# A change to a kernel

A Trainium2 kernel in Tile. Each change is traced through the code before it is run; then its result is given, and at the end why.

## The inputs

From the reference program:

~~~python
D_MODEL = 1024
BATCH = 1
SEQ = 2048
DEPTH = 1
DEC_BATCH = 8
DEC_SEQ = 1
PAST_LEN = 2048
PAGE_SIZE = 128
N_META = 16
BLOCK = 128
HEAD_DIM = 64
SSD_WIDTH = 3 * D_MODEL // 8
SSD_HEADS = SSD_WIDTH // HEAD_DIM
SSD_GROUPS = 2
SSD_STATE = 128
SSD_CONV = 4
SSD_XBC = SSD_WIDTH + 2 * SSD_GROUPS * SSD_STATE
SB_WIDTH = 3 * D_MODEL // 8
SB_HEADS = SB_WIDTH // HEAD_DIM
SB_BIAS_INIT = -6.0
RG_WIDTH = D_MODEL // 4
RG_BLOCKS = 4
RG_BLOCK_DIM = RG_WIDTH // RG_BLOCKS
RG_CONV = 4
RG_C = 8.0
MIX_WIDTH = SSD_WIDTH + SB_WIDTH + RG_WIDTH
IN_COLS = 2 * SSD_WIDTH + 2 * SSD_GROUPS * SSD_STATE + SSD_HEADS + 3 * SB_WIDTH + 2 * RG_WIDTH
D_FF = 2816
FFN_CONV = 3
EPS = 1e-6
kernel_name = 'hymba_ssd_stickbreak_rglru_convffn_step'
_first_inputs = setup_inputs
_narrow_inputs = setup_inputs
~~~

The reference program's inputs, by name, type and shape:

~~~text
x_prompt: float32 [1, 2048, 1024]
x_sample: float32 [8, 1, 1024]
cache_k: float32 [1, 160, 128, 6, 64]
cache_v: float32 [1, 160, 128, 6, 64]
page_table: int32 [8, 16]
state_ssm: float32 [1, 8, 6, 64, 128]
state_ssm_conv: float32 [1, 8, 3, 896]
state_rg: float32 [1, 8, 256]
state_rg_conv: float32 [1, 8, 3, 256]
state_ffn_conv: float32 [1, 8, 2, 2816]
meta_tokens: float32 [16, 1024]
norm1: float32 [1, 1024]
w_in: float32 [1, 1024, 2950]
ssd_conv_w: float32 [1, 4, 896]
ssd_conv_b: float32 [1, 896]
ssd_dt_bias: float32 [1, 6]
ssd_a_log: float32 [1, 6]
ssd_d: float32 [1, 6]
ssd_norm: float32 [1, 384]
q_norm: float32 [1, 64]
k_norm: float32 [1, 64]
sb_bias: float32 [1, 6]
sb_out_norm: float32 [1, 384]
rg_conv_w: float32 [1, 4, 256]
rg_conv_b: float32 [1, 256]
rg_wa: float32 [1, 4, 64, 64]
rg_ba: float32 [1, 4, 64]
rg_wx: float32 [1, 4, 64, 64]
rg_bx: float32 [1, 4, 64]
rg_lambda: float32 [1, 256]
rg_out_norm: float32 [1, 256]
w_out: float32 [1, 1024, 1024]
norm2: float32 [1, 1024]
w_up: float32 [1, 1024, 5632]
ffn_conv_w: float32 [1, 3, 2816]
ffn_conv_b: float32 [1, 2816]
w_down: float32 [1, 2816, 1024]
~~~

## The kernel

This version passes the check below. Parts that the changes do not touch are left out, as marked.

~~~python
from contextlib import ExitStack
import concourse.bass as bass
import concourse.tile as tile
from concourse import mybir
from concourse.bass import ds
from concourse.masks import make_identity
F32 = mybir.dt.float32
F32R = mybir.dt.float32r
I32 = mybir.dt.int32
BF16 = mybir.dt.bfloat16
AF = mybir.ActivationFunctionType
ALU = mybir.AluOpType
AX = mybir.AxisListType
PSUM = bass.MemoryType.PSUM
DRAM = bass.MemoryType.DRAM
D = 1024
NK = 8
T = 2064
NMETA = 16
NQ = 4
CH = 512
TAIL = 16
SOFF = 32
SMALL = 40
SCOL = CH + TAIL
WL = SCOL + 8
H = 6
HD = 64
NF = 22
EPS = 1e-6
NPAGE = 16
PACK = 2 * NK + 16 + 4 * H + 512 + 7 * 5 + 2 * 5 + NF * 4
C_ERF = 0.044715
C_TANH = 0.7978845608028654
def build(tc, a, o):
    nc = tc.nc
    ctx = ExitStack()
    with ctx:
        cp = ctx.enter_context(tc.tile_pool(name="cp", bufs=1))
        wp = ctx.enter_context(tc.tile_pool(name="wp", bufs=1))
        tp = ctx.enter_context(tc.tile_pool(name="tp", bufs=1))
        pm = ctx.enter_context(tc.tile_pool(name="pm", bufs=1, space=PSUM))
        dp = ctx.enter_context(tc.tile_pool(name="dp", bufs=1, space=DRAM))
        N = dict(
            t=6, xk=3, rb=2, hl=2, sz=6, R=2, ah_=3, al_=2, b4=3, su=5, lq=3, lk=2, lv=2, pg=3, pu=3, msm=8, ssm=10, dsm=11, mr=2, sr=4,
            dr=4, pr=2, ah=3, w=7, mm=3, mp=1, z=1, tr=1, acc=1, sd=1,
        )
        cur = ["m"]
        done = set()
        st = {}
        P = {}
        cnt = [0]
        def mk(pool, shape, dt, tag, bufs):
            cnt[0] += 1
            t = pool.tile(list(shape), dt, tag=tag, name=f"{tag}_{cnt[0]}", bufs=bufs)
            return t
        def const(shape, dt, tag):
            return mk(cp, shape, dt, tag, 1)
        def ps(tag):
            return mk(pm, [128, 512], F32, tag, N[tag])
        def mps():
            st["mps"] = i = st.get("mps", -1) + 1
            if "late" in st:
                return ps(("mm", "z", "mm", "sd", "mm", "tr", "mp", "acc")[i % 8])
            return ps("mp" if i % 4 == 3 and "fp" not in done else "mm")
        def two(a_, b_, free):
            st[a_] = 1 - st.get(a_, 1)
            return ps(b_ if st[a_] and free in done else a_)
        def zps():
            return two("z", "sd", ("ssd", 3))
        def trps():
            return two("tr", "mp", "fp")
        def tmp(tag="t"):
            return mk(tp, [128, WL + 3], F32, tag, N[tag])
        def hl():
            return mk(P["ph"], [128, WL], F32R, "hl", N["hl"])
        def sd(tag, dt=F32):
            if cur[0] == "p":
                return mk(P["ph"], [128, 516], dt, "pu", N["pu"])
            if cur[0] == "d":
                return mk(P["ap"], [128, 384], dt, "su", N["su"])
            return mk(P["ap"], [128, 516 if tag == "R" else 512], dt, tag, N[tag])
        def sm():
            k = cur[0] + "sm"
            return mk(tp, [128, 32], F32, k, N[k])
        def sr(n=30):
            k = cur[0] + "r"
            return mk(tp, [128, n], F32, f"{k}{n}", N[k] * (2 if n == 30 else 1))
        def ld(tag):
            return mk(P["ap"], [128, 512], F32R, tag, N[tag])
        def pg():
            return mk(P["ph"], [128, 384], F32, "pg", N["pg"])
        def b3(shape, dt=F32):
            return mk(P["ap"], shape, dt, "b4", N["b4"])
# ... lines 95 to 100 left out
        def direct(src, shape, tag):
            t = const(shape, F32, tag)
            nc.scalar.dma_start(t, src)
            return t
        def dram(shape, tag):
            return mk(dp, shape, F32, tag, 1)
        def rows(t):
            return 128 if t < 4 else SMALL
        def ntok(c):
            return CH if c < 3 else WL
        def ntile(c):
            return 4 if c < 3 else 5
# ... lines 113 to 125 left out
        def pieces(c):
            return [(0, CH)] if c < 3 else [(0, WL // 2), (WL // 2, WL // 2)]
        def rounded(hi, x, pool=False):
            if pool:
                nc.gpsimd.tensor_tensor(hi, x, zcol[:x.shape[0]].to_broadcast(list(x.shape)), ALU.add)
            else:
                nc.scalar.copy(hi, x)
        def ffn_plan(c):
# ... lines 134 to 139 left out
            for g in groups:
                for j, f in enumerate(g):
                    for half in range(2):
                        yield "up", f, half
                        for _ in range({2: (2, 0), 4: (1, 1)}[m][half] if j == 0 else 2 if j == 1 and half == 0 else 0):
                            if downs:
                                yield downs.pop(0)
                assert not downs
                downs = [("down", g, i) for i in range(len(g))]
            yield from downs
# ... lines 150 to 166 left out
            def part(name, *i, shape=(128, NK, 128)):
                src = a[name]
                for j in i:
                    src = src[j]
                return (name, *i), src, list(shape)
            def quarter(name, n, q):
                return part(name, q, shape=(128, 2, n))
# ... lines 174 to 202 left out
        def wbuf(dt):
            return mk(wp, [128, 1024], dt, "w", N["w"])
        def fetch():
# ... lines 206 to 210 left out
            if key[0] == "seven":
                _, i, f, nm = key
                if nm == "a11":
                    for x in ((i, f), (1 - i, f + 2 * i)):
                        if x[1] < NF and ("raw", *x) not in st:
                            st["raw", *x] = [mk(P["lp"], [128, 1024], F32, "raw", 4) for _ in range(2)]
                            for j, t in enumerate(st["raw", *x]):
# ... lines 218 to 243 left out
        def sums(i, f, nm):
            r0, r1 = st["raw", i, f]
            s_ = st["sums", i, f] = st.get(("sums", i, f), {})
            def new(k, x, y, op):
                s_[k] = mk(P["ph"], [128, 516], F32, "pu", N["pu"])[:, :512]
                nc.gpsimd.tensor_tensor(s_[k], x, y, op)
# ... lines 250 to 261 left out
        def split_part():
            if raws:
                raw, two_, key, shape, n = raws.pop(0)
                if key[0] == "seven" and two_ is None:
                    two_ = sums(*key[1:])
                if two_ is None:
                    two_ = hi, lo = wbuf(F32R), wbuf(F32R)
                    st["nw"] = nw = st.get("nw", 0) + 1
                    far = key[0] in ("w_out", "w_up", "w_down")
                    rounded(hi[:, :n], raw[:, :n], nw > 2 and not far)
                    (nc.gpsimd if far else nc.vector).tensor_tensor(lo[:, :n], raw[:, :n], hi[:, :n].bitcast(F32), ALU.subtract)
                    kept[key] = dram([2, 128, n], "ws" + "_".join(map(str, key)))
# ... lines 274 to 277 left out
        def wpart():
            while len(parts) < 2 and raws:
                split_part()
            return parts.pop(0)
        def evac(out, p, rb=None):
            if rb is not None:
                nc.vector.tensor_tensor(out, p, rb, ALU.mult)
            else:
                nc.scalar.copy(out, p)
        def rstd(ss, n, count, tag="rs"):
            r = ss.shape[0]
            v = sr()
            nc.vector.tensor_scalar(v[:r, :n], ss, 1.0 / count, EPS, ALU.mult, ALU.add)
            w = sr()
            nc.gpsimd.tensor_tensor(w[:r, :n], v[:r, :n], mhalf[:r, :n], ALU.pow)
            return w[:r, :n]
        def rms_T(sq, c, mat, count):
            rb = tmp("rb")
            for c0, n in pieces(c):
                p = mps()
                for i, x in enumerate(sq):
                    nc.tensor.matmul(p[:, :n], mat, x[:, c0:c0 + n], start=(i == 0), stop=(i == len(sq) - 1))
                nc.scalar.activation(rb[:, c0:c0 + n], p[:, :n], AF.Ln, scale=1.0 / count, bias=eps)
            st["rms"] = nc.scalar.activation(rb[:, :ntok(c)], rb[:, :ntok(c)], AF.Exp, scale=-0.5)
            return rb
# ... lines 303 to 316 left out
        def split(hi, lo, x):
            rounded(hi, x)
            nc.vector.tensor_tensor(lo, x, hi.bitcast(F32), ALU.subtract)
        def split_gain(hi, lo, x, g):
            r = nc.scalar.activation(hi, x, AF.Copy, scale=g)
            nc.vector.scalar_tensor_tensor(lo, x, g, hi.bitcast(F32), ALU.mult, ALU.subtract)
            return r
        def new_hx(pool=None):
            pool = pool or cp
            w = WL if pool is cp else CH
            return (mk(pool, [128, NK, w], F32R, "hxh", 1), mk(pool, [128, NK, w], F32R, "hxl", 1))
        def rms_rows(x, r, n):
            sq = sd("R").bitcast(BF16)
            ss = sr(1)
            nc.scalar.activation(sq[:r, :n], x, AF.Square, accum_out=ss[:r])
            return rstd(ss[:r], 1, n)
# ... lines 333 to 345 left out
        def lin_N(n, hx, c, out, ts=range(4)):
            pt = [mps() for t in ts]
            for q in range(4):
                wh, wl = wpart()
                for i, t in enumerate(ts):
                    r = rows(t)
                    x = [h[:, :, t * 128:t * 128 + r] for h in hx] if t < 4 else st["hsm"]
                    for k in range(2):
                        kk = 2 * q + k
                        for j, (h_, w_) in enumerate(((x[0], wh), (x[0], wl), (x[1], wh))):
                            nc.tensor.matmul(pt[i][:r, :n], h_[:, kk, :], w_[:, k, :],
                                             start=(kk == 0 and j == 0), stop=(kk == NK - 1 and j == 2))
                if q == 3:
                    for i, t in enumerate(ts):
# ... lines 360 to 381 left out
        def softplus_into(out, x, r, n, sign=1.0):
            l = log1p_exp_neg_abs(x, r, n)
            m = sm()
            nc.vector.tensor_scalar(m[:r, :n], x, sign, 0.0, ALU.mult, ALU.max)
            nc.vector.tensor_tensor(out, m[:r, :n], l[:r, :n], ALU.add)
        def samp_state(name, nb, taps):
            n = nb * (taps - 1) * 8
            v = mk(P["ph"], [128, n], F32, f"{name}0", 1).rearrange("p (b k s) -> p b k s", b=nb, s=8)
            w = mk(P["ph"], [128, nb * 8], F32, f"{name}1", 1).rearrange("p (b s) -> p b s", s=8)
            nc.sync.dma_start(v, a[name])
            return v, w
        def samp_out(dst, v, w, taps):
            nc.sync.dma_start(dst[:, :, 0:taps - 2, :], v[:, :, 1:taps - 1, :])
            nc.sync.dma_start(dst[:, :, taps - 2, :], w)
        def conv(outs, c, wts, j, hs, taps, samp, nsamp, rb=None, buf=None):
            W = ntok(c)
# ... lines 398 to 402 left out
            for p, c0, n in outs:
                evac(buf[:, nh + c0:nh + c0 + n], p[:, :n], None if rb is None else rb[:, c0:c0 + n])
                if rb is None:
                    nc.scalar.activation(acc[:, c0:c0 + n], p[:, :n], AF.Identity,
                                         bias=wts[:, j, taps:taps + 1], scale=wts[:, j, taps - 1:taps])
            if rb is not None:
                nc.scalar.activation(acc[:, :W], buf[:, nh:nh + W], AF.Identity,
                                     bias=wts[:, j, taps:taps + 1], scale=wts[:, j, taps - 1:taps])
# ... lines 411 to 420 left out
        def norm1(c):
            W = ntok(c)
# ... lines 423 to 461 left out
        def norm_late(c):
            W, xs = ntok(c), st["xs"]
            sq = tmp("rb")
            for k, x in enumerate(xs):
                s2 = sq if k == 0 else tmp("xk")
                st["x0"] = nc.scalar.activation(s2[:, :W], x[:, :W], AF.Square)
                if k:
                    nc.vector.tensor_tensor(sq[:, :W], sq[:, :W], s2[:, :W], ALU.add)
            st[c, "rb"] = rms_T([sq], c, ones, D)
            st["x0"] = st["rms"]
        def x_load(x, c, k):
            nc.sync.dma_start(x[:, :CH], a["xT"][:, k, c * CH:(c + 1) * CH])
            if c == 3:
                nc.sync.dma_start(x[:, CH:WL], a["xs24T"][:, k, :])
        def scaled(out, x, g, rb, W):
            nc.vector.scalar_tensor_tensor(out[:, :W], x[:, :W], g, rb[:, :W], ALU.mult, ALU.mult)
        def inproj(c):
            hx = st[c, "hx"]
            W = ntok(c)
            posts = []
            for which in ("q", "k"):
                qcs, todo = [], []
                r3 = []
                for b in range(3):
                    w = wpart()
                    qc = tmp()
                    todo.append((qc, lin_T(w, hx, c), b))
                    if c == 0 and which == "q" and b < 2:
                        if b == 0:
                            yield 5.2
                            continue
                        norm_late(c)
                    rb = st.get((c, "rb"))
                    for q, outs, _ in todo:
                        for p, c0, n in outs:
# ... lines 497 to 506 left out
            for b, q in enumerate(qcs):
                squares(q, b, c, r3)
            if rb is not None:
                rsn = const([128, 4], F32, "rsn")
                p = mps()
# ... lines 512 to 522 left out
            def out_v(t, p):
                r = rows(t)
                v = tmp("t" if t < 4 else "xk")
                nc.scalar.activation(v[:r, :384], p[:r, :384], AF.Copy, scale=1.0 if rb is None else rsn[:, t:t + 1])
                ts.append((t, v))
            def out_z(t, p):
                r = rows(t)
                s = tmp()
                rs = 1.0 if rb is None else rsn[:, t:t + 1]
                nc.scalar.activation(s[:r, :384], p[:r, :384], AF.Sigmoid, scale=rs)
                nc.vector.scalar_tensor_tensor(st[c, "dtr"][:r, t, :], p[:r, 384:390], rs, dtb[:r], ALU.mult, ALU.add)
                nc.vector.scalar_tensor_tensor(s[:r, :384], p[:r, :384], rs, s[:r, :384], ALU.mult, ALU.mult)
                nc.sync.dma_start(zds[c][t], s[:r, :384])
# ... lines 536 to 549 left out
            for j in range(7):
# ... lines 551 to 555 left out
                nc.vector.tensor_tensor(s[:, :W], acc[:, :W], s[:, :W], ALU.mult)
                nc.sync.dma_start(xbd[c][j], s[:, :W])
                yield 5.2
                yield next(few, 0.0)
                if c == 3 and j == 3:
                    yield from post_v(ts, c)
                if j == 0:
                    st["rgl"]()
                    yield 2.0
                if j == 1:
                    yield from rglru_out(c)
                for _ in range(3):
                    yield next(nxt, 0.0)
            if c == 3:
                samp_out(o["sconvs"], scv, nscv, 4)
                nc.sync.dma_start(o["nsconv"], hist)
            done.add(("in", c))
        def none(*_):
            yield 0.0
        def squares(qc, b, c, r3):
            if not r3:
                r3.append(mk(P["ph"], [128, 3, WL], F32, "r3", 1))
            nc.scalar.activation(r3[0][:, b, :ntok(c)], qc[:, :ntok(c)], AF.Square)
        def sums_qk(qc, b, c, r3):
            W = ntok(c)
            r3 = r3[0]
            sq = r3[:, b, :]
            for c0, n in pieces(c):
                p = mps()
                nc.tensor.matmul(p[:, :n], pair, sq[:, c0:c0 + n], start=True, stop=True)
                st["sum"] = nc.scalar.activation(r3[:, b, c0:c0 + n], p[:, :n], AF.Identity, scale=1.0 / HD, bias=eps)
            yield 0.9
        def post_qk(qcs, c, which, r3):
            W = ntok(c)
# ... lines 590 to 612 left out
        def post_v(ts, c):
            for t, vn in ts:
                r = rows(t)
                out_rows(o["nv"], o["vs"], vn, c, t)
                vh = mk(P["ph"], [128, 768], F32R, "vh", 2).rearrange("p (h d) -> p h d", h=H)
                vv = vn[:r, :384].rearrange("p (h d) -> p h d", h=H)
                split(vh[:r, :, 0:64], vh[:r, :, 64:128], vv)
                if t < 4:
                    nc.sync.dma_start(vts[c][t * 128:(t + 1) * 128], vh.bitcast(F32))
                else:
                    nc.sync.dma_start(vtt, vh[:TAIL].bitcast(F32))
                yield 0.25
        def out_rows(dst, dsts, src, c, t):
            if t < 4:
                r0 = c * CH + t * 128
                nc.sync.dma_start(dst[r0:r0 + 128, :], src[:, :384])
            else:
                nc.sync.dma_start(dst[T - TAIL:T, :], src[:TAIL, :384])
                nc.sync.dma_start(dsts, src[SOFF:SOFF + 8, :384])
        def rglru(hx, c):
            W = ntok(c)
            rb = st.get((c, "rb"))
            if c == 3:
                srv, nsrv = samp_state("s_rg_conv", 2, 4)
# ... lines 637 to 644 left out
            for j in range(2):
                w = wpart()
                outs = lin_T(w, hx, c)
                xc = conv(outs, c, rw, j, rhist, 4, srv, nsrv, st.get((c, "rb")))
                yield 5.2
                yield next(st['few'], 0.0)
# ... lines 651 to 657 left out
                for p, c0, n in outs:
                    evac(gr[:, c0:c0 + n], p[:, :n], None if rb is None else rb[:, c0:c0 + n])
                    if rb is None:
                        nc.scalar.activation(sq[:, c0:c0 + n], p[:, :n], AF.Square)
                if rb is not None:
                    nc.gpsimd.tensor_tensor(sq[:, :W], gr[:, :W], gr[:, :W], ALU.mult)
                yT.append(sq)
# ... lines 665 to 667 left out
            def last():
                if todo:
                    todo()
                if c == 3:
                    nc.sync.dma_start(o["nrg"], rgst)
                    nc.sync.dma_start(o["nrgconv"], rhist)
                    nc.sync.dma_start(o["rgs"], nsrg)
                    samp_out(o["rgconvs"], srv, nsrv, 4)
            st["rgl"] = last
        def rglru_gates(xc, j, c, srg, nsrg, gr, sq):
            W = ntok(c)
# ... lines 679 to 713 left out
        def rglru_out(c):
            W = ntok(c)
            yT = st["yT"]
            sq = [mk(P["ph"], [128, WL], F32R, "hl", N["hl"]).bitcast(F32) for j in range(2)]
            for j in range(2):
                nc.scalar.activation(sq[j][:, :W], yT[j][:, :W], AF.Square)
            rb = rms_T(sq, c, ones, 256)
            for j in range(2):
                scaled(yT[j], yT[j], grg[:, j:j + 1], rb, W)
                nc.sync.dma_start(mixT[c][:, 6 + j, :], yT[j][:, :W])
            yield 1.0
        def mix_store(y, r, c, t, b0, g):
            p = ps("sd" if cur[0] == "d" else "tr")
            for b in range(3):
                nc.tensor.transpose(p[:, b * 128:b * 128 + r], y[:r, b * 128:(b + 1) * 128], ident[:r, :r])
            m = sd("al_")
            mv = m[:, :384].rearrange("p (b t) -> p b t", b=3)[:, :, :r]
            nc.vector.tensor_tensor(mv, p[:, :384].rearrange("p (b t) -> p b t", b=3)[:, :, :r],
                                    g[:, :, None].to_broadcast([128, 3, r]), ALU.mult)
            for c0, r0, n in ((t * 128, 0, 128),) if t < 4 else ((CH, 0, TAIL), (SCOL, SOFF, 8)):
                nc.sync.dma_start(mixT[c][:, b0:b0 + 3, c0:c0 + n], mv[:, :, r0:r0 + n])
        def ssd(c):
            W = ntok(c)
            nt_ = ntile(c)
            dtr, zs = st[c, "dtr"], st[c, "zs"]
            n = nt_ * H
            dt = mk(cp, [128, 5, H], F32, "dt", 1)
            dta = mk(cp, [128, 5, H], F32, "dta", 1)
            softplus_into(dt[:, :nt_, :].rearrange("p t h -> p (t h)"), dtr[:, :nt_, :].rearrange("p t h -> p (t h)"),
                          128, n)
            nc.vector.tensor_tensor(dta[:, :nt_, :], dt[:, :nt_, :], av[:, None, :].to_broadcast([128, nt_, H]), ALU.mult)
            yield 3.0
            for t in range(nt_):
                r = 128 if t < 4 else TAIL
                p = ps("sd")
                with tc.issue_after(st["pe"].ins):
                    nc.tensor.matmul(p[:H, :r], dta[:r, t, :], umask[:r, :r], start=True, stop=True)
                ct = sd("")
                nc.vector.tensor_copy(ct[:H, :r], p[:H, :r])
                nc.sync.dma_start(cts[c][t, :, :r], ct[:H, :r])
            yield 1.0
            for t in range(nt_):
                r = 128 if t < 4 else TAIL
                s0 = t * 128
                xbc = b3([128, 7, 128])
                if t == 4:
                    nc.vector.memset(xbc[:, :, TAIL:SOFF], 0.0)
                for c0, r0, n in ((s0, 0, 128),) if t < 4 else ((CH, 0, TAIL), (SCOL, SOFF, 8)):
                    nc.sync.dma_start(xbc[:, :, r0:r0 + n], xbd[c][:, :, c0:c0 + n].rearrange("j p t -> p j t"))
                sl = slice(0, r)
                cc = sm()
                p1 = ps("sd")
                nc.tensor.matmul(p1[:r, 0:H], umask[:r, :r], dta[:r, t, :], start=True, stop=True)
                nc.vector.tensor_copy(cc[:r, :H], p1[:r, 0:H])
                E = b3([128, 780])
                nc.vector.tensor_scalar(E[:r, 768:774], cc[:r, :H], -1.0, None, ALU.mult)
                Eh = E[:, :768].rearrange("p (h t) -> p h t", h=H)
                nc.sync.dma_start(Eh[:, :, :r], cts[c][t, :, :r].partition_broadcast(128))
                nc.vector.tensor_scalar(E[:, 774:780].rearrange("p (h o) -> p h o", o=1), Eh[:, :, r - 1:r], -1.0, None, ALU.mult)
                for h in range(H):
                    nc.scalar.activation(Eh[:r, h, :r], Eh[:r, h, :r], AF.Relu, bias=cc[:r, h:h + 1], scale=-1.0)
                if r == 128:
                    nc.scalar.activation(E, E, AF.Exp, scale=-1.0)
                else:
                    ev = E[:r, :768].rearrange("p (h t) -> p h t", h=H)[:, :, :r]
                    nc.scalar.activation(ev, ev, AF.Exp, scale=-1.0)
                    nc.scalar.activation(E[:r, 768:774], E[:r, 768:774], AF.Exp, scale=-1.0)
                    nc.scalar.activation(E[:, 774:780], E[:, 774:780], AF.Exp, scale=-1.0)
                Ev = E[:r, :768].rearrange("p (h t) -> p h t", h=H)[:, :, :r]
                ecum = E[:r, 768:774]
                px = ps("sd")
                for b in range(3):
                    nc.tensor.transpose(px[:r, b * 128:(b + 1) * 128], xbc[:, b, sl], ident)
                pxv = px[:r, :384].rearrange("p (h d) -> p h d", h=H)
                xdt = sd("sz")
                xdv = xdt[:r, :384].rearrange("p (h d) -> p h d", h=H)
                nc.vector.tensor_tensor(xdv, pxv, dt[:r, t, :, None].to_broadcast([r, H, HD]), ALU.mult)
                xD = sd("sz")
                xDv = xD[:r, :384].rearrange("p (h d) -> p h d", h=H)
                nc.vector.tensor_tensor(xDv, pxv, dv[:r, :, None].to_broadcast([r, H, HD]), ALU.mult)
                xe = sd("al_")
                xev = xe[:r, :384].rearrange("p (h d) -> p h d", h=H)
                nc.gpsimd.tensor_tensor(xev, xdv, Ev[:, :, r - 1:r].to_broadcast([r, H, HD]), ALU.mult)
                pb = ps("sd")
                for b in range(2):
                    nc.tensor.transpose(pb[:r, b * 128:(b + 1) * 128], xbc[:, 3 + b, sl], ident)
                bn = sd("ah_")
                nc.scalar.copy(bn[:r, :256], pb[:r, :256])
                pc = ps("sd")
                for g in range(2):
                    nc.tensor.matmul(pc[:r, g * 128:g * 128 + r], xbc[:, 3 + g, sl], xbc[:, 5 + g, sl], start=True, stop=True)
                cb = sd("R")
                cbv = cb[:r, :256].rearrange("p (g t) -> p g t", g=2)[:, :, :r]
                nc.vector.tensor_tensor(cbv, pc[:r, :256].rearrange("p (g t) -> p g t", g=2)[:, :, :r],
                                        umask[:r, None, :r].to_broadcast([r, 2, r]), ALU.mult)
                w = b3([128, H, 128])
                for g in range(2):
                    nc.vector.tensor_tensor(w[:r, g * 3:g * 3 + 3, :r], Ev[:, g * 3:g * 3 + 3, :],
                                            cbv[:, g:g + 1, :].to_broadcast([r, 3, r]), ALU.mult)
                yield 2.0
                hst = sst["h"]
                pi = ps("sd")
                for g in range(2):
                    nc.tensor.matmul(pi[:r, g * 192:(g + 1) * 192], xbc[:, 5 + g, sl], hst[:, g * 192:(g + 1) * 192],
                                     start=True, stop=True)
                y = sd("sz")
                if t == 4:
                    nc.vector.memset(y[:SMALL, :384], 0.0)
                yv = y[:r, :384].rearrange("p (h d) -> p h d", h=H)
                nc.vector.tensor_tensor(yv, pi[:r, :384].rearrange("p (h d) -> p h d", h=H),
                                        ecum[:, :, None].to_broadcast([r, H, HD]), ALU.mult)
                py = ps("sd")
                for h in range(H):
                    nc.tensor.matmul(py[:r, h * 64:(h + 1) * 64], w[:r, h, :r], xdt[:r, h * 64:(h + 1) * 64],
                                     start=True, stop=True)
                nc.vector.tensor_tensor(y[:r, :384], y[:r, :384], py[:r, :384], ALU.add)
                pst = ps("sd")
                for g in range(2):
                    nc.tensor.matmul(pst[:, g * 192:(g + 1) * 192], bn[:r, g * 128:(g + 1) * 128],
                                     xe[:r, g * 192:(g + 1) * 192], start=True, stop=True)
                hn = mk(cp, [128, 384], F32, "hst", 2)
                nc.vector.tensor_tensor(hn.rearrange("p (h d) -> p h d", h=H), hst.rearrange("p (h d) -> p h d", h=H),
                                        E[:, 774:780, None].to_broadcast([128, H, HD]), ALU.mult)
                nc.vector.tensor_tensor(hn, hn, pst[:, :384], ALU.add)
                sst["h"] = hn
                nc.gpsimd.tensor_tensor(y[:r, :384], y[:r, :384], xD[:r, :384], ALU.add)
                if t == 4:
                    nc.sync.dma_start(o["nssm"], hn)
                    yield from ssd_sample(y, xbc, dt, dta)
                    r = SMALL
                zt = sd("al_")
                nc.sync.dma_start(zt[:r, :384], zs[t][:r])
                nc.vector.tensor_tensor(y[:r, :384], y[:r, :384], zt[:r, :384], ALU.mult)
                rs = rms_rows(y[:r, :384], r, 384)
                nc.scalar.activation(y[:r, :384], y[:r, :384], AF.Copy, scale=rs)
                mix_store(y, r, c, t, 0, gssd)
                yield 2.0
        def ssd_sample(y, xbc, dt, dta):
            sl = slice(SOFF, SOFF + 8)
            pick = ident[0:SMALL, SOFF:SMALL]
            pd = ps("sd")
            for q, src in enumerate((dt, dta)):
                for b in range(3):
                    e = sd("R")[:, :128]
                    nc.vector.tensor_copy(e[:SMALL].rearrange("p (j d) -> p j d", j=2),
                                          src[:SMALL, 4, 2 * b:2 * b + 2, None].to_broadcast([SMALL, 2, HD]))
                    nc.tensor.matmul(pd[:, (q * 3 + b) * 8:(q * 3 + b) * 8 + 8], e[:SMALL], pick, start=True, stop=True)
            dts = mk(tp, [128, 3, 8], F32, "dts", 1)
            eas = mk(tp, [128, 3, 8], F32, "eas", 1)
            nc.vector.tensor_tensor(dts, pd[:, 0:24].rearrange("p (b s) -> p b s", b=3), xbc[:, 0:3, sl], ALU.mult)
            nc.scalar.activation(eas, pd[:, 24:48].rearrange("p (b s) -> p b s", b=3), AF.Exp)
            ys = mk(tp, [128, 3, SMALL], F32, "ysT", 1)
            nc.vector.memset(ys, 0.0)
            p = ps("sd")
            for j in range(4):
                nc.tensor.transpose(p[:8, j * 128:(j + 1) * 128], xbc[:, 3 + j, sl], ident)
            bc = b3([128, 780])
            nc.vector.tensor_copy(bc[:8, :512], p[:8, :512])
            bv = bc[:8, :512].rearrange("s (k g n) -> s k g n", k=2, g=2)
            for half in range(2):
                for b in range(3):
                    nc.sync.dma_start(bcd[:, half, :, b, :], bv[:, :, (b + half) // 2, :])
            yield 1.0
            for s in range(8):
                hs = sd("sz")[:, :384].rearrange("p (b n) -> p b n", b=3)
                nc.sync.dma_start(hs, a["s_ssm"][:, s])
                hn = sd("ah_")[:, :384].rearrange("p (b n) -> p b n", b=3)
                pr = sd("al_")[:, :384].rearrange("p (b n) -> p b n", b=3)
                bc = b3([128, 780])
                for half in range(2):
                    nc.sync.dma_start(bc[half * 64:(half + 1) * 64, :768], bcd[s, half].rearrange("k b n -> (k b n)").partition_broadcast(64))
                for k in range(2):
                    pv = bc[:, k * 384:(k + 1) * 384].rearrange("p (b n) -> p b n", b=3)
                    if k == 0:
                        nc.vector.tensor_tensor(hn, pv, dts[:, :, s:s + 1].to_broadcast([128, 3, 128]), ALU.mult)
                        nc.gpsimd.tensor_tensor(hs, hs, eas[:, :, s:s + 1].to_broadcast([128, 3, 128]), ALU.mult)
                        nc.vector.tensor_tensor(hn, hn, hs, ALU.add)
                        nc.sync.dma_start(o["ssms"][:, s], hn)
                    else:
                        nc.vector.tensor_tensor(pr, hn, pv, ALU.mult)
                nc.vector.tensor_reduce(ys[:, :, SOFF + s:SOFF + s + 1], pr, axis=AX.X, op=ALU.add)
                yield 2.0
            p = ps("sd")
            for b in range(3):
                nc.tensor.transpose(p[:SMALL, b * 128:(b + 1) * 128], ys[:, b, :], ident)
            nc.vector.tensor_copy(y[SOFF:SMALL, :384], p[SOFF:SMALL, :384])
            px = ps("sd")
            for b in range(3):
                nc.tensor.transpose(px[:SMALL, b * 128:(b + 1) * 128], xbc[:, b, 0:SMALL], ident)
            xD = sd("al_")
            nc.vector.tensor_tensor(xD[SOFF:SMALL, :384].rearrange("p (h d) -> p h d", h=H),
                                    px[SOFF:SMALL, :384].rearrange("p (h d) -> p h d", h=H),
                                    dv[SOFF:SMALL, :, None].to_broadcast([8, H, HD]), ALU.mult)
            nc.vector.tensor_tensor(y[SOFF:SMALL, :384], y[SOFF:SMALL, :384], xD[SOFF:SMALL, :384], ALU.add)
        def kload(c, b, j):
            k = ld("lk")
            sc = kts[c]
            for q in range(2):
                nc.sync.dma_start(k[q * 64:(q + 1) * 64, :CH].bitcast(F32), sc[q, j * 64:(j + 1) * 64, b, :])
            return k
        def vload(c, h):
            v = ld("lv")[:, :512].rearrange("p (t d) -> p t d", t=4)
            nc.sync.dma_start(v.bitcast(F32), vts[c][:, h, :].rearrange("(t p) d -> p t d", p=128))
            return v
        def stick(ps, rr, nk, bias, nbias, carry, mask):
            sz = sd("sz")
            R = sd("R")
            nc.scalar.activation(sz[:rr, :nk], ps[:rr, :nk], AF.Sigmoid, bias=bias)
            nc.scalar.activation(R[:rr, :nk], ps[:rr, :nk], AF.Sigmoid, bias=nbias, scale=-1.0)
            if mask:
                mask(sz, R)
# ... lines 925 to 932 left out
            nc.vector.tensor_tensor(sz[:rr, :nk], sz[:rr, :nk], R[:rr, 1:nk + 1], ALU.mult)
            nxt = mk(tp, [128, 1], F32, cur[0] + "cy", 10)
            nc.gpsimd.tensor_copy(nxt[:rr], R[:rr, 0:1])
            return sz, nxt[:rr]
        def attention(c):
# ... lines 938 to 940 left out
            def turn():
                if ready:
                    pvs.append(ready.pop(0)())
                    yield 0.45
                if len(pvs) > 1 or (pvs and not ready):
                    yield from pvs.pop(0)()
            behind = []
            for hd, kc, half in pairs:
                banks = []
                for i in range(2):
                    hd.score(kc, half, i)
                    yield 0.75
                    if len(behind) > 1 and behind[0]:
                        ready.append(behind[0].pop(0))
                    yield from turn()
# ... lines 956 to 968 left out
        class attention_head:
            def __init__(self, c, h):
                self.c, self.h = c, h
                self.carry = [None] * 4
                self.q = None
                self.kv = {}
                self.ws = {}
                self.acc = None
            def load(self, kc):
                c, h = self.c, self.h
                b, j = h // 2, h % 2
                if self.q is None:
                    self.q = ld("lq"), ld("lq")
                    for q in range(2):
                        for hl, qt in enumerate(self.q):
                            nc.sync.dma_start(qt[q * 64:(q + 1) * 64, :CH].bitcast(F32), qts[c][hl, j * 64:(j + 1) * 64, b, :])
                if kc not in self.kv:
                    self.kv[kc] = kload(kc, b, j), vload(kc, h)
                return self.kv[kc]
# ... lines 988 to 995 left out
                def mask(sz, sm):
                    d = slice(nk - 128, nk)
                    nc.gpsimd.affine_select(out=sz[:, d], in_=sz[:, d], pattern=[[-1, 128]],
                                            compare_op=ALU.is_gt, fill=0.0, base=0, channel_multiplier=1)
                    nc.gpsimd.affine_select(out=sm[:, d], in_=sm[:, d], pattern=[[-1, 128]],
                                            compare_op=ALU.is_gt, fill=1.0, base=0, channel_multiplier=1)
                h = self.h
                self.ws[kc, t], self.carry[t] = stick(p, 128, nk, sbb[:, h:h + 1], sbn[:, h:h + 1], self.carry[t], mask if diag else None)
            def banks(self, kc, half):
                diag = kc == self.c
                nb = 2 * half + 2 if diag else 4
                return [lambda k0=k0: self.turned(kc, half, k0, nb) for k0 in range(0, nb, 2)]
            def turned(self, kc, half, k0, nb):
# ... lines 1009 to 1012 left out
                for kb in (k0, k0 + 1):
                    ts = [t for t in (2 * half, 2 * half + 1) if not diag or t >= kb]
                    for x, t in enumerate(ts):
                        nc.tensor.transpose(p[:, n + x * 128:n + x * 128 + 128], self.ws[kc, t][:, kb * 128:(kb + 1) * 128], ident)
# ... lines 1017 to 1022 left out
                def pv():
                    if self.acc is None:
                        self.acc = ps("acc")
                    for kb, c0, q0, m in cols:
                        for i, w in enumerate((wh, wl)):
                            nc.tensor.matmul(self.acc[:, q0:q0 + m], vT[:, kb, :], w[:, c0:c0 + m], start=diag and half == 0 and kb == 0 and i == 0,
                                             stop=kc == 0 and kb == nb - 1 and i == 1, skip_group_check=True)
                    yield 0.2
                    if kc == 0 and half == 1 and k0 + 2 == nb:
                        yield from self.close()
                return pv
# ... lines 1034 to 1046 left out
        def sb_norm(y, r, c, t):
            rs = rms_rows(y, r, 384)
            nc.scalar.activation(y, y, AF.Copy, scale=rs)
            mix_store(y, r, c, t, 3, gsb)
        def attention_tail():
# ... lines 1052 to 1067 left out
            nc.vector.tensor_scalar(im96, m96, -1.0, 1.0, ALU.mult, ALU.add)
            acc = ps("acc")
            carry = None
            R_ = 96
            for kc in range(NQ, -1, -1):
                nk = CH if kc < NQ else TAIL
                p = zps()
                for h in range(H):
# ... lines 1076 to 1082 left out
                    for hl in range(2):
                        nc.tensor.matmul(p[:R_, :nk], qp[hl][:, h * 96:(h + 1) * 96], kT[:, :nk],
                                         start=(h == 0 and hl == 0), stop=(h == H - 1 and hl == 1))
                def mask(sz, sm):
                    nc.vector.tensor_tensor(sz[:R_, :TAIL], sz[:R_, :TAIL], m96, ALU.mult)
                    nc.vector.tensor_tensor(sm[:R_, :TAIL], sm[:R_, :TAIL], im96, ALU.max)
# ... lines 1089 to 1099 left out
                for kb in range(nb):
# ... lines 1101 to 1104 left out
                    for i, x in enumerate((wh, wl)):
                        for half in range(2):
                            nc.tensor.matmul(acc[:R_, :384].rearrange("p (h d) -> p h d", h=H), x[:bk, kb * 96:(kb + 1) * 96],
                                             vv[:bk, :, half, :], start=(kc == NQ and i + half == 0),
                                             stop=(kc == 0 and kb == nb - 1 and i + half == 2))
                yield 3.0
# ... lines 1111 to 1115 left out
        def attention_sample():
            qs = st["qs"]
            p = ps("tr")
# ... lines 1119 to 1127 left out
            def page_load(dst, src, i):
                with ExitStack() as es:
                    if len(issued) >= 4:
                        es.enter_context(tc.issue_after(issued[-4].ins))
                    v = nc.gpsimd.value_load(pti[0:1, i:i + 1], min_val=0, max_val=a["n_pool"] - 1)
                issued.append(nc.gpsimd.dma_start(dst, src[ds(v, 1)].rearrange("o p d -> p (o d)")))
                tc.add_manual_dep(issued[-1].ins, st["pe"].ins.name,
                                  mybir.DependencyInfo(mybir.DependencyClass.Sync, mybir.DependencyReason.DATA), reason="pages")
# ... lines 1136 to 1156 left out
                pt = ps("tr")
# ... lines 1158 to 1177 left out
                p = ps("tr")
# ... lines 1179 to 1185 left out
        def outproj(c):
            W = ntok(c)
# ... lines 1188 to 1226 left out
        def ffn(c):
            W = ntok(c)
            hx, xs, rb = st[c, "h2"], st[c, "x2"], st[c, "rb2"]
            sfv, nsfv = samp_state("s_ffn_conv", NF, 3) if c == 3 else (None, None)
            def gate(g):
                s = tmp()
                nc.scalar.activation(s[:, :W], g[:, :W], AF.Sigmoid)
                nc.vector.tensor_tensor(g[:, :W], g[:, :W], s[:, :W], ALU.mult)
                if rb is not None:
                    nc.gpsimd.tensor_tensor(g[:, :W], g[:, :W], rb[:, :W], ALU.mult)
                return g
            def token_sums():
                for n in range(4):
                    st["tt", n] = [mk(P["lp"], [128, 4, HW_], F32R, f"tt{n}{j}", 1) for j in range(2)]
                A, B = slice(0, HW_), slice(HW_, W)
# ... lines 1242 to 1254 left out
            def seven(f, i, out):
                A, B = slice(0, HW_), slice(HW_, W)
                banks = [mps()[:, :HW_] for _ in range(3)]
                def x(k0, s):
                    return [h[:, k0:k0 + 4, s] for h in hx]
                def prod(b, xx, first=False):
                    wh, wl = wpart()
                    for k in range(4):
                        for j, (w_, h_) in enumerate(((wh, xx[0]), (wh, xx[1]), (wl, xx[0]))):
                            nc.tensor.matmul(banks[b], w_[:, k, :], h_[:, k, :], start=first and k == 0 and j == 0, stop=k == 3 and j == 2,
                                             skip_group_check=True)
                def add(o_, p, q):
                    nc.vector.tensor_tensor(o_, p, q, ALU.add)
# ... lines 1268 to 1291 left out
            def finish(f, g, u):
                hi, lo = act(f)
                nc.vector.tensor_tensor(g[:, :W], g[:, :W], u, ALU.mult)
                rounded(hi[:, :W], g[:, :W])
                nc.vector.tensor_tensor(lo[:, :W], g[:, :W], hi[:, :W].bitcast(F32), ALU.subtract)
                acts[f] = hi, lo
# ... lines 1298 to 1312 left out
            def act(f):
                tag = "ah" if c == 0 or f % 5 < 3 else "xk" if f % 5 == 3 else "b4"
                if tag == "ah":
                    return [mk(P["ph"], [128, WL], F32R, t, N["ah"]) for t in ("ah", "al")]
                if tag == "xk":
                    return [mk(tp, [128, WL + 3], F32R, tag, N[tag])[:, :WL] for _ in range(2)]
                if c < 3:
                    return [mk(tp, [128, WL + 3], F32R, "rb", N["rb"])[:, :WL] for _ in range(2)]
                return [mk(P["lp"], [128, WL], F32R, "a5", 2) for _ in range(2)]
# ... lines 1322 to 1350 left out
            HW_ = W // 2
# ... lines 1352 to 1387 left out
        def chain(*gens):
            for g in gens:
                yield from g
        def wait(*keys):
            for k in keys:
                while k not in done:
                    yield None
# ... lines 1395 to 1416 left out
        def then(g, *keys):
            yield from g
            done.update(keys)
        side = ExitStack()
        P["ap"] = side.enter_context(tc.tile_pool(name="ap", bufs=1, side="right"))
        early = ExitStack()
        P["ph"] = early.enter_context(tc.tile_pool(name="hp", bufs=1))
        def switch():
            early.close()
            P["ph"] = ctx.enter_context(tc.tile_pool(name="fp", bufs=1))
            ysm = mk(P["ph"], [128, 384], F32, "ysm", 1)
            nc.vector.memset(ysm, 0.0)
            st["ysm"] = ysm
            done.add("fp")
            yield 0.0
        def switch_late():
            side.close()
            P["lp"] = ctx.enter_context(tc.tile_pool(name="lp", bufs=1, side="right"))
            yield 0.0
        def small():
            yield from attention_sample()
            yield from wait("tail")
            cur[0] = "s"
            sb_norm(st["ysm"][:SMALL], SMALL, 3, 4)
# ... lines 1441 to 1449 left out
        def cut(n, b=None):
            v = pack[:, pos[0]:pos[0] + n]
            pos[0] += n
            return v if b is None else v.rearrange("p (b k) -> p b k", b=b)
# ... lines 1454 to 1478 left out
        cur[0] = "d"
# ... lines 1480 to 1482 left out
        cur[0] = "m"
# ... lines 1484 to 1497 left out
        mingle((
# ... lines 1499 to 1501 left out
            ("s", chain(*(chain(wait(("in", c)), then(attention(c), ("att", c))) for c in range(3)),
                        wait("fp"), then(attention_tail(), "tail"), then(attention(3), ("att", 3))),
             lambda: 3.45 if "fp" in done else 4.7),
            ("d", chain(*(chain(wait(("in", c)), then(ssd(c), ("ssd", c))) for c in range(NQ))), 7.5),
            ("p", chain(wait("fp", ("ffn", 0)), then(small(), "small")), 10.0),
        ))
_FLAT = ("w_inT", "w_zdt", "w_v", "w_out", "w_up", "w_down")
_OUTS = {
# ... lines 1510 to 1513 left out
def layout(inp):
# ... lines 1515 to 1525 left out
    def col(n):
        return f[n].reshape(-1, 128).T
    def head(n):
        return np.tile(f[n][0], 2)[:, None]
    def taps(wt, b, nb):
        return np.concatenate([wt[0], b], 0).reshape(-1, nb, 128).transpose(2, 1, 0).reshape(128, -1)
# ... lines 1532 to 1535 left out
    heads = np.tile(np.concatenate([f[n][0] for n in ("ssd_dt_bias", "ssd_a_log", "ssd_d", "sb_bias")]), (128, 1))
# ... lines 1537 to 1541 left out
    def chans(s, nb):
        return s.reshape(8, -1, nb, 128).transpose(3, 2, 1, 0)
# ... lines 1544 to 1550 left out
    def seg(s, n):
        return w[:, :, s:s + n].reshape(4, 2, 128, n).transpose(0, 2, 1, 3)
# ... lines 1553 to 1559 left out
    c["b48"] = np.tile(bias, 8)[:, None]
    i = np.arange(TAIL)
    c["m96"] = np.tile((i[None, :] < i[:, None]), (H, 1)).astype(np.float32)
# ... lines 1563 to 1569 left out
    def chans(s):
        return np.ascontiguousarray(s.transpose(3, 2, 1, 0).reshape(1, 8, s.shape[2], -1))
    def rows(s):
        return np.ascontiguousarray(s.transpose(2, 1, 0).reshape(s.shape[2], -1))
    def prompt(s):
        return np.ascontiguousarray(s.transpose(2, 1, 0).reshape(1, 1, s.shape[2], -1))
# ... lines 1576 to 1583 left out
def program(nc, arrays):
    a, o = {}, {}
    for n, x in arrays.items():
        ap = nc.dram_tensor("in_" + n, x.shape, mybir.dt.from_np(x.dtype), kind="ExternalInput").ap()
        a[n] = ap
    for n, s in _OUTS.items():
        o[n] = nc.dram_tensor("out_" + n, s, F32, kind="ExternalOutput").ap()
    a["n_pool"] = arrays["cv"].shape[0]
    for n in _FLAT:
        v = a[n]
        lead = len(v.shape) - 3
        names = "abc"[:lead]
        a[n] = v.rearrange(" ".join(names) + " p k c -> " + " ".join(names) + " p (k c)")
    with tile.TileContext(nc, schedule_with_timeline_sim=True) as tc:
        build(tc, a, o)
def kernel(**inputs):
    import concourse.bacc as _bacc
    from concourse.bass_utils import run_bass_kernel_spmd as _run
    arrays = layout(inputs)
    nc = _bacc.Bacc("TRN2", target_bir_lowering=False, num_devices=1)
    program(nc, arrays)
    r = _run(nc, [{"in_" + n: x for n, x in arrays.items()}], core_ids=[0])
    return unlay({n: r.results[0]["out_" + n] for n in _OUTS})
~~~

## The check

Each version is built for the chip and then run in the instruction-level simulator with its race detector on. The run must end, and the outputs must be finite and agree with the reference within bounds. A version can fail by a data race, a semaphore race, a deadlock, NaN or inf, wrong values, a read of memory that it has not written, or a refusal by the build. The simulator fills memory that was never written with NaN and refuses most reads of bytes that still belong to an earlier tile. Tile gives a tile its slot at its first write; tiles of one tag take their slots in the order in which the code first writes them, while other ready work may be reordered; a deadlock over slots is found when the kernel is built.

## Change 1, to the kernel above

~~~diff
--- before.py
+++ after.py
@@ -62,7 +62,10 @@
             st["mps"] = i = st.get("mps", -1) + 1
             if "late" in st:
                 return ps(("mm", "z", "mm", "sd", "mm", "tr", "mp", "acc")[i % 8])
-            return ps("mp" if i % 4 == 3 and "fp" not in done else "mm")
+            return ps("mm")
+        def sps():
+            st["sps"] = i = st.get("sps", -1) + 1
+            return ps("mp" if i % 2 and "fp" not in done else "sd")
         def two(a_, b_, free):
             st[a_] = 1 - st.get(a_, 1)
             return ps(b_ if st[a_] and free in done else a_)
@@ -723,7 +726,7 @@
                 nc.sync.dma_start(mixT[c][:, 6 + j, :], yT[j][:, :W])
             yield 1.0
         def mix_store(y, r, c, t, b0, g):
-            p = ps("sd" if cur[0] == "d" else "tr")
+            p = sps() if cur[0] == "d" else ps("tr")
             for b in range(3):
                 nc.tensor.transpose(p[:, b * 128:b * 128 + r], y[:r, b * 128:(b + 1) * 128], ident[:r, :r])
             m = sd("al_")
@@ -745,7 +748,7 @@
             yield 3.0
             for t in range(nt_):
                 r = 128 if t < 4 else TAIL
-                p = ps("sd")
+                p = sps()
                 with tc.issue_after(st["pe"].ins):
                     nc.tensor.matmul(p[:H, :r], dta[:r, t, :], umask[:r, :r], start=True, stop=True)
                 ct = sd("")
@@ -762,7 +765,7 @@
                     nc.sync.dma_start(xbc[:, :, r0:r0 + n], xbd[c][:, :, c0:c0 + n].rearrange("j p t -> p j t"))
                 sl = slice(0, r)
                 cc = sm()
-                p1 = ps("sd")
+                p1 = sps()
                 nc.tensor.matmul(p1[:r, 0:H], umask[:r, :r], dta[:r, t, :], start=True, stop=True)
                 nc.vector.tensor_copy(cc[:r, :H], p1[:r, 0:H])
                 E = b3([128, 780])
@@ -781,7 +784,7 @@
                     nc.scalar.activation(E[:, 774:780], E[:, 774:780], AF.Exp, scale=-1.0)
                 Ev = E[:r, :768].rearrange("p (h t) -> p h t", h=H)[:, :, :r]
                 ecum = E[:r, 768:774]
-                px = ps("sd")
+                px = sps()
                 for b in range(3):
                     nc.tensor.transpose(px[:r, b * 128:(b + 1) * 128], xbc[:, b, sl], ident)
                 pxv = px[:r, :384].rearrange("p (h d) -> p h d", h=H)
@@ -794,12 +797,12 @@
                 xe = sd("al_")
                 xev = xe[:r, :384].rearrange("p (h d) -> p h d", h=H)
                 nc.gpsimd.tensor_tensor(xev, xdv, Ev[:, :, r - 1:r].to_broadcast([r, H, HD]), ALU.mult)
-                pb = ps("sd")
+                pb = sps()
                 for b in range(2):
                     nc.tensor.transpose(pb[:r, b * 128:(b + 1) * 128], xbc[:, 3 + b, sl], ident)
                 bn = sd("ah_")
                 nc.scalar.copy(bn[:r, :256], pb[:r, :256])
-                pc = ps("sd")
+                pc = sps()
                 for g in range(2):
                     nc.tensor.matmul(pc[:r, g * 128:g * 128 + r], xbc[:, 3 + g, sl], xbc[:, 5 + g, sl], start=True, stop=True)
                 cb = sd("R")
@@ -812,7 +815,7 @@
                                             cbv[:, g:g + 1, :].to_broadcast([r, 3, r]), ALU.mult)
                 yield 2.0
                 hst = sst["h"]
-                pi = ps("sd")
+                pi = sps()
                 for g in range(2):
                     nc.tensor.matmul(pi[:r, g * 192:(g + 1) * 192], xbc[:, 5 + g, sl], hst[:, g * 192:(g + 1) * 192],
                                      start=True, stop=True)
@@ -822,12 +825,12 @@
                 yv = y[:r, :384].rearrange("p (h d) -> p h d", h=H)
                 nc.vector.tensor_tensor(yv, pi[:r, :384].rearrange("p (h d) -> p h d", h=H),
                                         ecum[:, :, None].to_broadcast([r, H, HD]), ALU.mult)
-                py = ps("sd")
+                py = sps()
                 for h in range(H):
                     nc.tensor.matmul(py[:r, h * 64:(h + 1) * 64], w[:r, h, :r], xdt[:r, h * 64:(h + 1) * 64],
                                      start=True, stop=True)
                 nc.vector.tensor_tensor(y[:r, :384], y[:r, :384], py[:r, :384], ALU.add)
-                pst = ps("sd")
+                pst = sps()
                 for g in range(2):
                     nc.tensor.matmul(pst[:, g * 192:(g + 1) * 192], bn[:r, g * 128:(g + 1) * 128],
                                      xe[:r, g * 192:(g + 1) * 192], start=True, stop=True)
@@ -851,7 +854,7 @@
         def ssd_sample(y, xbc, dt, dta):
             sl = slice(SOFF, SOFF + 8)
             pick = ident[0:SMALL, SOFF:SMALL]
-            pd = ps("sd")
+            pd = sps()
             for q, src in enumerate((dt, dta)):
                 for b in range(3):
                     e = sd("R")[:, :128]
@@ -864,7 +867,7 @@
             nc.scalar.activation(eas, pd[:, 24:48].rearrange("p (b s) -> p b s", b=3), AF.Exp)
             ys = mk(tp, [128, 3, SMALL], F32, "ysT", 1)
             nc.vector.memset(ys, 0.0)
-            p = ps("sd")
+            p = sps()
             for j in range(4):
                 nc.tensor.transpose(p[:8, j * 128:(j + 1) * 128], xbc[:, 3 + j, sl], ident)
             bc = b3([128, 780])
@@ -893,11 +896,11 @@
                         nc.vector.tensor_tensor(pr, hn, pv, ALU.mult)
                 nc.vector.tensor_reduce(ys[:, :, SOFF + s:SOFF + s + 1], pr, axis=AX.X, op=ALU.add)
                 yield 2.0
-            p = ps("sd")
+            p = sps()
             for b in range(3):
                 nc.tensor.transpose(p[:SMALL, b * 128:(b + 1) * 128], ys[:, b, :], ident)
             nc.vector.tensor_copy(y[SOFF:SMALL, :384], p[SOFF:SMALL, :384])
-            px = ps("sd")
+            px = sps()
             for b in range(3):
                 nc.tensor.transpose(px[:SMALL, b * 128:(b + 1) * 128], xbc[:, b, 0:SMALL], ident)
             xD = sd("al_")
~~~

### Trace

1. Hunks in order.
- `mps`: before the "late" phase it returned tag `mp` when `i % 4 == 3 and "fp" not in done`, otherwise `mm`. It now always returns `mm`. `N` is unchanged: mm=3, mp=1, z=1, tr=1, acc=1, sd=1.
- New `sps`: a counter in `st["sps"]`. Odd calls take `mp` while "fp" is not in `done`; all other calls take `sd`.
- `mix_store`: in stream "d" the bank comes from `sps()`, otherwise from `tr`.
- `ssd`, first loop: `p` (the `[:H, :r]` cumulative sum) from `sps()`.
- `ssd`, second loop: `p1`, `px`, `pb`, `pc`, `pi`, `py`, `pst` from `sps()`.
- `ssd_sample`: `pd`, `p`, `p`, `px` from `sps()`.
No shape, DRAM tile, SBUF tag or explicit semaphore is altered.

2. Bank total. 3+1+1+1+1+1 = 8 tiles of [128, 512] F32, 2 KiB per partition each, which is exactly the 8 banks that the Trainium skill's PSUM page gives. The tags and their `bufs` are the same, so there is no change of space. Every `sps` tile has the same shape as an `mps` tile, so the size of `mp` is unchanged too.

3. `sps` by hand. The first call has i = 0 and gives `sd`, i = 1 gives `mp`, i = 2 gives `sd`. For c = 0 the first loop takes four tiles: sd, mp, sd, mp. Tile t = 0 of the second loop then takes p1=sd, px=mp, pb=sd, pc=mp, pi=sd, py=mp, pst=sd, and `mix_store`=mp. That is eight calls, so t = 1 begins on sd again. Does any of these stay open while a later one of its tag is first written? `p1` is read by `tensor_copy(cc...)` at once. `px` is read by the `xdv` and `xDv` multiplies before `pc` (also mp) is written. `pb` is read by `nc.scalar.copy(bn...)` before `pi`. `pc` is read by the `cbv` multiply before `py`. `pi` is read into `yv` before `pst`. `py` is read by the add into `y` before the `mix_store` bank. Each reader needs only operands already produced earlier in the code, so the d stream by itself closes no cycle.

4. `ssd_sample`. `pd` is written by six matmuls, and the `e` tiles between them come from tag `su` (the `sd("R")` helper in stream "d"), not from PSUM. It is read by `dts` and `eas` before the next bank. The last `p` and `px` are each copied or multiplied right after their transposes. These close whether the tags are sd or mp.

5. Sharing of `mp` with other streams. `trps` is `two("tr", "mp", "fp")`, and `two` picks `b_` only if "fp" is in `done`; from that moment `sps` stops taking `mp`. A d tile taken on `mp` just before the switch has its reader traced before the next yield, as step 3 shows, so the first `trps` tile on `mp` simply waits for it. `zps` can use `sd` only after ("ssd", 3). No cycle between streams is seen there.

6. Now the other side: who needed the `mp` bank through `mps`? The users printed are `rms_T`, `sums_qk`, `lin_N` and `seven`. `rms_T` and `sums_qk` take one bank per piece and read it straight after. `seven` takes three in `banks = [mps()[:, :HW_] for _ in range(3)]`. `lin_N` takes `pt = [mps() for t in ts]` with default `ts=range(4)`, which makes four tiles.

7. `lin_N` before the change. Any four consecutive `mps` counters contain exactly one with i % 4 == 3. So before "fp" the four tiles are three `mm` and one `mp`, whatever the starting counter, and this fits mm=3 plus mp=1. After the change the four are `mm, mm, mm, mm` with N["mm"] = 3.

8. Are all four open together? The loop is `for q in range(4): wh, wl = wpart(); for i, t in enumerate(ts)`. At q = 0 it writes pt[0], pt[1], pt[2], pt[3] with `start=(kk == 0 and j == 0)`. At q = 1 and q = 2 it adds to all four. Only at q = 3, kk = 7, j = 2 does `stop` come, and the readout is under `if q == 3`. The body of the readout is left out, but `out_v` and `out_z` show its callbacks reading `p[:r, ...]` of a finished bank. So pt[0..2] hold the three `mm` slots from q = 0 through q = 3, and pt[3] has its first write at q = 0. That write needs a slot from pt[0], pt[1] or pt[2].

9. Could the scheduler escape by running the q = 1..3 matmuls of pt[0] ahead of pt[3]'s q = 0 matmul? They need the later weight quarters. `split_part` takes `hi, lo = wbuf(F32R), wbuf(F32R)` per part, tag `w`, N["w"] = 7. Quarters 0, 1 and 2 use 6 slots, quarter 3 hi takes the 7th, and quarter 3 lo needs a slot released by quarter 0 (assuming no older `w` tile remains). Quarter 0's `wh` and `wl` are both read by pt[3]'s q = 0 matmuls, `(x[0], wh), (x[0], wl), (x[1], wh)`, so they stay held. pt[0] at q = 3 reads `wl` of quarter 3. The cycle is:
- pt[3] at q = 0 waits for an `mm` slot from pt[0..2];
- the readout of pt[0..2] waits for their q = 3 matmuls;
- those wait for quarter 3 `wl`, hence for a `w` slot of quarter 0;
- quarter 0's slots wait for pt[3] at q = 0.
The cycle holds even with the most generous reordering; in code order on TensorE it closes sooner.

10. Is `lin_N` used with four row tiles before "late"? The call lines (around 536 to 549) and parts of `inproj` and `mingle` are left out. `out_v` and `out_z` take (t, p), with `rows(t)` distinguishing t < 4 from t = 4, and `ntile(c)` is 4 for c < 3. The default `range(4)` fits all row tiles of a chunk sharing one pass over the quarters. `out_v` and `out_z` sit in `inproj`, whose buffers come from the early `hp` pool that `switch` closes when it adds "fp". So `mps` gives `mm` for every one of these tiles. A caller passing at most three tiles would avoid the cycle.

11. Remaining places. No new operand is illegal: transposes and matmuls still write PSUM, and VectorE or ScalarE reads it. The d matmuls start with `start=True` and are complete before being read, so stale written-bits in the `mp` bank do not matter. No GpSimd instruction gains a PSUM operand. `seven` takes three tiles, and "late" keeps its own rotation.

12. Weighing. The alternation in the ssd stream is sound. The loss of the fourth bank in `lin_N` is a slot cycle independent of timing, first met at chunk 0's row-major projection. Slot allocation is part of scheduling, so the build should find it before anything is simulated. The forecast is a deadlock; the remaining doubt is the left-out call of `lin_N`.

Verdict before the run: it deadlocks (chance of passing: 7 in 100).

### Result

The version deadlocked.

~~~text
DeadlockException: Deadlock detected!
Tile w_159_569 (needed by I-571, InstTensorTensor from kernel.py::275) is waiting for a slot of tag 'w' of pool 'wp' (bufs=7); all of that tag's slots are held by w_137_460, w_138_461, w_140_467, w_154_535, w_155_536, w_157_542, w_158_568.
Tile mm_153_534 (needed by I-562, InstMatmult from kernel.py::359) is waiting for a slot of tag 'mm' of pool 'pm' (bufs=3); all of that tag's slots are held by mm_150_531, mm_151_532, mm_152_533.
Tile xk_290_1299 (needed by I-1300, InstDMACopy from kernel.py::476) is waiting for a slot of tag 'xk' of pool 'tp' (bufs=3); all of that tag's slots are held by xk_279_1237, xk_280_1242, xk_289_1294.
Tile lq_371_1708 (needed by I-1710, InstDMACopy from kernel.py::987) is waiting for a slot of tag 'lq' of pool 'ap' (bufs=3); all of that tag's slots are held by lq_332_1544, lq_333_1545, lq_370_1707.
If the tiles on a line above must be live at the same time, raise bufs= for their tag or give some of them another tag.
  line 1607, in kernel: program(nc, arrays)
  line 1600, in program: with tile.TileContext(nc, schedule_with_timeline_sim=True) as tc:
~~~

## Trying a fix

Steps 8 and 9 found this: mm_153_534, wanted by I-562, is the fourth bank, with mm_150 to mm_152 holding all three slots; w_159_569 lacks the eighth `w` slot. A repair can supply a fourth bank and keep `sps` off it until its readout is traced.

~~~diff
--- before.py
+++ after.py
@@ -59,12 +59,12 @@
         def ps(tag):
             return mk(pm, [128, 512], F32, tag, N[tag])
-        def mps():
+        def mps(tag="mm"):
             st["mps"] = i = st.get("mps", -1) + 1
             if "late" in st:
                 return ps(("mm", "z", "mm", "sd", "mm", "tr", "mp", "acc")[i % 8])
-            return ps("mm")
+            return ps(tag)
         def sps():
             st["sps"] = i = st.get("sps", -1) + 1
-            return ps("mp" if i % 2 and "fp" not in done else "sd")
+            return ps("mp" if i % 2 and "fp" not in done and not st.get("wide") else "sd")
         def two(a_, b_, free):
             st[a_] = 1 - st.get(a_, 1)
@@ -348,5 +348,6 @@
             return outs
         def lin_N(n, hx, c, out, ts=range(4)):
-            pt = [mps() for t in ts]
+            st["wide"] = len(ts) > 3
+            pt = [mps("mp" if i == 3 else "mm") for i in range(len(ts))]
             for q in range(4):
                 wh, wl = wpart()
@@ -528,4 +529,6 @@
                 v = tmp("t" if t < 4 else "xk")
                 nc.scalar.activation(v[:r, :384], p[:r, :384], AF.Copy, scale=1.0 if rb is None else rsn[:, t:t + 1])
+                if t == 3:
+                    st["wide"] = False
                 ts.append((t, v))
             def out_z(t, p):
@@ -537,4 +540,6 @@
                 nc.vector.scalar_tensor_tensor(s[:r, :384], p[:r, :384], rs, s[:r, :384], ALU.mult, ALU.mult)
                 nc.sync.dma_start(zds[c][t], s[:r, :384])
+                if t == 3:
+                    st["wide"] = False
             yield from lin_N(384, hx, c, out_v)
             yield from chain(*posts)
~~~

Four row tiles now use three `mm` banks and one `mp` bank. While they are open, possibly across left-out yields, `sps` takes only `sd`, as before the change; its own `mp` tiles are read before each yield. The bank total stays eight and the late rotation keeps its phase. The doubt is a left-out `mps` user, such as the gates in chunk 3, that needs four banks open, or another readout callback. The first would deadlock; the second only leaves `mp` idle. Chance of passing: 81 in 100.

The patched version passed the check.

The run confirms that three `mm` banks plus a reserved `mp` bank serve `lin_N`; the patched version was not run on a chip. The patch cures the fault and keeps the ssd alternation, giving up `mp` for `sps` while `lin_N` holds it. That `lin_N` yields while its banks are open was a guess at left-out lines, and no run tested the `wide` flag alone, so its need is not proven.

## Why change 1 failed

The deciding rule comes from the code and the message: a tile needs a free slot at its first write, so three slots cannot serve four banks that are live together. The first three banks stay live until the readout under `if q == 3`, and they cannot run ahead to it: the message's `w` line shows all seven weight slots held while a later weight tile waits. Before the change the `i % 4 == 3` line of `mps` protected `lin_N`: any four consecutive counters gave three `mm` tiles and one `mp` while "fp" was not done.

On a chip. The build stops while the instructions are being ordered, so no program exists and nothing reaches a chip.

The trace in hindsight. The forecast was right, by the right cause. Steps 7 and 8 decided it.

Step 9 is partly false: "quarter 3 hi takes the 7th". Six matmuls per row tile put I-562 at the first matmul of the fourth tile in quarter 0. w_154 and w_155 already exist then, so they are likely quarter 1. w_158 and w_159 are likely quarter 2, and w_159 is the one that blocks. By the same naming pattern, w_137 and w_138 are likely quarter 0's pair. w_140 and w_157 are likely raw loads for later quarters, made by `fetch`, whose body is partly left out; the step did not count such tiles.

Step 6 is false in "The users printed are": `inproj` also calls `p = mps()` after `rsn`.

Step 10 is too wide in "whose buffers come from the early `hp` pool": `out_v` and `out_z` take `v` and `s` from `tmp`, whose pool is `tp`. Its forecast does not turn on this. The step also rested on left-out call lines. The consecutive names mm_150 to mm_153 settle that doubt. The pass of the patched version also shows that, for the check, no left-out user of `mps` needed a fourth bank before "late".

To carry over. When a change moves a rotating bank helper onto fewer tags, find each caller that keeps several of its tiles open across a loop and compare that number with the `bufs` of the tags left. Check also that the weights such a caller needs later do not wait on slots its blocked tile still has to release. If a bank is handed back to that caller, check who else now takes it while the caller holds it.
